# A change to a kernel

A Trainium2 kernel in raw Bass. Each change is traced through the code before it is run; then its result is given, and at the end why.

## The inputs

From the reference program:

~~~python
D_MODEL = 1024
BATCH = 1
SEQ = 256
DEPTH = 1
GLA_HEADS = 4
GLA_DK = 64
GLA_DV = 128
GLA_RANK = 16
GLA_TAU = 16.0
GLA_CHUNK = 64
MOBA_HEADS = 8
MOBA_HD = 64
MOBA_BLOCK = 256
MOBA_TOPK = 3
MOBA_QCHUNK = 64
ROPE_THETA = 10000.0
MIX_WIDTH = GLA_HEADS * GLA_DV + MOBA_HEADS * MOBA_HD
IN_SPLITS = (GLA_HEADS * GLA_DK, GLA_HEADS * GLA_DK, GLA_HEADS * GLA_DV, GLA_HEADS * GLA_DV,
             GLA_RANK, MOBA_HEADS * MOBA_HD, MOBA_HEADS * MOBA_HD, MOBA_HEADS * MOBA_HD)
IN_WIDTH = sum(IN_SPLITS)
PEER_HEADS = 8
PEER_NKEYS = 128
PEER_N = PEER_NKEYS * PEER_NKEYS
PEER_QDIM = 256
PEER_TOPK = 16
PEER_TOKCHUNK = 128
EPS = 1e-6
DEPTH_2 = 2
PLE_DIM = 256
BLOCK = 128
SB_HEADS = 8
SB_DIM = 64
SB_WIDTH = SB_HEADS * SB_DIM
HG_HEADS = 4
HG_DK = 128
HG_DV = 128
HG_QK = HG_HEADS * HG_DK
HG_V = HG_HEADS * HG_DV
HG_CHUNK = 64
AB_SPLITS = [SB_WIDTH] * 3 + [HG_QK] * 2 + [HG_V] * 2
AB_IN = sum(AB_SPLITS)
AB_OUT = SB_WIDTH + HG_V
SW_HEADS = 16
SW_KV_HEADS = 4
def setup_inputs(seed=0):
    out = dict(first_inputs(seed))
    for name, value in second_inputs(seed + 1).items():
        if name != "x":
            out[name + "_2"] = value
    return out
def setup_inputs(seed=0):
    import zlib
    import numpy as np
    out = dict(_drawn_inputs(seed))
    spreads = {}
    factors = {'gla_b_alpha': 2.838,
     'gla_out_norm_w': 4.944,
     'moba_q_norm_w': 8.0,
     'moba_k_norm_w': 8.0,
     'mix_scale': 5.554,
     'norm2_w': 25.589,
     'mix_norm_2': 3.925,
     'hg_out_norm_2': 7.07,
     'q_norm_2': 8.0,
     'k_norm_2': 8.0,
     'sinks_2': 64.0,
     'ffn_norm_2': 3.456,
     'ffn_conv_b_2': 3.612,
     'ple_norm_2': 64.0,
     'rel_bias_2': 4.992}
    for name, (base, spread) in spreads.items():
        noise = np.random.default_rng([zlib.crc32(name.encode()), seed]).standard_normal(out[name].shape)
        drawn = base * np.exp(spread * noise) if base else spread * noise
        out[name] = __import__('jax').numpy.asarray(drawn.astype(out[name].dtype))
    for name, factor in factors.items():
        out[name] = (out[name] * factor).astype(out[name].dtype)
    return out
~~~

## The kernel

This version passes the check below. Parts that the changes do not touch are left out, as marked.

~~~python
from contextlib import ExitStack
import numpy as np
import concourse.bass as bass
from concourse import mybir
F32 = mybir.dt.float32
F32R = mybir.dt.float32r
U32 = mybir.dt.uint32
ALU = mybir.AluOpType
ACT = mybir.ActivationFunctionType
AX = mybir.AxisListType.X
P = 128
D = 1024
S = 256
TT = S // P
KC = D // P
EPS = 1e-6
NEG = -1e30
GH, GDK, GDV, GRANK, CH = 4, 64, 128, 16, 64
HD = 64
# ... lines 20 to 25 left out
BANK = 512
# ... lines 27 to 49 left out
J, N = {}, {}
_at = 0
for _name, _n in PLAN:
    J[_name], N[_name] = _at, _n
# ... lines 54 to 73 left out
def shape_constants():
# ... lines 75 to 89 left out
    half = HD // 2
# ... lines 91 to 117 left out
def build(nc, a, out, at):
    ctx = ExitStack()
    with ctx:
        sems = {}
        def sem(name):
            if name not in sems:
                sems[name] = ctx.enter_context(nc.semaphore(name))
            return sems[name]
        def sb(name, shape, dt=F32):
            return ctx.enter_context(nc.sbuf_tensor(name, shape, dt))
        SLOT, HALF = 4096, 2048
        O_RAW, O_HI, O_LO, O_SCR, O_XN, O_X, O_T, O_PROJ, O_A, O_B, O_END = np.cumsum(
# ... lines 130 to 134 left out
        RAW = place("weights_raw", [P, 2 * SLOT], O_RAW)
# ... lines 136 to 139 left out
        XN = place("x_norm", [P, TT, D], O_XN)
        X = place("x_res", [P, TT, D], O_X)
# ... lines 142 to 148 left out
        HHI = place("hidden_hi", [P, FT, S], O_PROJ, F32R)
        HLO = place("hidden_lo", [P, FT, S], O_SCR, F32R)
# ... lines 151 to 154 left out
        B = place("work_b", [P, 4096], O_B)
        PHI = place("ple_hi", [P, 2, S], O_B + 1024, F32R)
        PLO = place("ple_lo", [P, 2, S], O_B + 1536, F32R)
        C = sb("consts", [P, sum(n for _, n in at.values())])
# ... lines 159 to 164 left out
        SS = sb("stats", [P, 120])
        PS = ctx.enter_context(nc.psum_tensor("ps", [P, 8, BANK], F32))
# ... lines 167 to 169 left out
        ident, cum, suf, incl, ones = (const(n) for n in ("ident", "cum", "suf", "incl", "ones"))
# ... lines 171 to 173 left out
        MIX_COL = {0: 56, 1: None, 2: None}
# ... lines 175 to 177 left out
        PAIRS = (0, 1, 2, 3)
        MIX_PAIRS = {0: PAIRS, 1: PAIRS, 2: PAIRS}
# ... lines 180 to 189 left out
        PT = A[:, 2048:4096].rearrange("p (b t) -> p b t", t=P)
# ... lines 191 to 199 left out
        OUTN = M2[:, 1024:2048].rearrange("p (t n) -> p t n", t=TT)
        SQ = M2[:, 2048:3072].rearrange("p (t n) -> p t n", t=TT)
# ... lines 202 to 218 left out
        VROW = B[0:72, 1200:1328]
# ... lines 220 to 281 left out
        pe_done, evac_done = sem("pe_done"), sem("evac_done")
        raw_loaded = [sem(f"raw_loaded{h}") for h in range(9)]
        hi_ready = [sem(f"hi_ready{h}") for h in range(5)]
        lo_ready = [sem(f"lo_ready{h}") for h in range(5)]
        xn_ready = [sem(f"xn_ready{t}") for t in range(TT)]
        pair_loaded = [sem(f"pair_loaded{n}") for n in range(TOPK)]
        last_v_loaded = [sem(f"last_v_loaded{k}") for k in range(4)]
        def cols512(m, c0, n=512):
# ... lines 290 to 297 left out
        RING = 4
        UP_BODIES = FT // RING
        def halves(n):
            return (2 * n, 2 * n + 1)
# ... lines 302 to 329 left out
        pieces, holder, raw_holder, uses, dmas = {}, [None] * 5, [None] * 9, [0] * 5, [0] * 9
# ... lines 331 to 361 left out
        def split_hi(eng, copy, name, n):
# ... lines 363 to 366 left out
            copy(w.hi[:, :], w.raw[:, :]).then_inc(hi_ready[w.h], 1)
        def split_lo(eng, name, n):
            w = pieces[name, n]
            eng.wait_ge(raw_loaded[w.r], w.landed)
            eng.wait_ge(hi_ready[w.h], w.count)
            eng.tensor_tensor(w.lo[:, :], w.raw[:, :], w.hi[:, :].bitcast(F32), ALU.subtract).then_inc(lo_ready[w.h], 1)
        def window_stats(block, t):
            ss, rs, n = ((8, 56, 8), (104, 72, 8), (40, 48, 4))[block]
# ... lines 375 to 379 left out
        def _(sp):
            def free(name, n):
                b = pieces[name, n].raw_before
                if b is not None:
                    sp.wait_ge(hi_ready[pieces[b].h], pieces[b].count)
                    sp.wait_ge(lo_ready[pieces[b].h], pieces[b].count)
            def load(name, n):
                w = pieces[name, n]
                free(name, n)
                sp.dma_start(part(w.raw, w.src.shape[1]), w.src).then_inc(raw_loaded[w.r], 16)
            sp.dma_start(C[:, 0:P], a["c_small"][:, 0:P]).then_inc(sem("ident_loaded"), 16)
            for t in range(TT):
                sp.dma_start(X[:, t, :], a["x"][0, t * P:(t + 1) * P, :]).then_inc(sem(f"x_loaded{t}"), 16)
# ... lines 393 to 408 left out
            for dst, src in ((LB_GAIN, a["gla_out_norm_w"]), (HG_GAIN, a["hg_out_norm_2"]), (QK_GAIN[0], a["moba_q_norm_w"]),
                             (QK_GAIN[1], a["moba_k_norm_w"]), (QK_GAIN[2], a["q_norm_2"]), (QK_GAIN[3], a["k_norm_2"]),
# ... lines 411 to 416 stand in the diff
                load("wout", p)
            sp.wait_ge(evac_done, END["relb"])
# ... lines 419 to 421 left out
            for p in halves(1):
# ... lines 423 to 430 left out
            sp.wait_ge(pe_done, END["subk_rest"])
            load("query", 5)
# ... lines 433 to 440 stand in the diff
            for p in halves(0):
                load("about", p)
            sp.wait_ge(pe_done, END["hg_L5"])
            sp.wait_ge(sem("h_bexp"), 1)
            for p in halves(1):
                load("about", p)
            def ffn_loads(l):
                def load_up(h, col):
                    src = up_w[l].rearrange("(c p) (g n) -> p c g n", p=P, g=2)
                    dst = RAW[:, h * HALF:(h + 1) * HALF].rearrange("p (c g n) -> p c g n", c=KC, g=2)
                    for g in range(2):
                        sp.dma_start(dst[:, :, g, :], src[:, :, g, bass.ds(col, P)]).then_inc(raw_loaded[h], 16)
# ... lines 453 to 457 left out
                with sp.Fori(1, UP_BODIES) as i:
                    for q in range(RING):
                        w = pieces[f"up{l}", q]
                        sp.wait_ge(hi_ready[w.h], i + (w.count - 1))
                        sp.wait_ge(lo_ready[w.h], i + (w.count - 1))
# ... lines 463 to 487 left out
            for t in range(TT):
                sp.wait_ge(sem("ple_added"), 2 * TT + 2 * t + 2)
                sp.dma_start(out[0, t * P:(t + 1) * P, :], X[:, t, :]).then_inc(sem("out_written"), 16)
# ... lines 491 to 501 stand in the diff
            def chunk_keys(keys, decay, width, part):
                pool.tensor_tensor(keys, part, decay, ALU.mult).then_inc(sem("keys_decayed"), 1)
# ... lines 504 to 506 left out
                    pool.tensor_tensor(KSC[:, c, 0:width], keys[:, c // 2], rows, ALU.mult).then_inc(sem("kst_ready"), 1)
            def gated_gain(gain, gates):
# ... lines 509 to 514 stand in the diff
            pool.wait_ge(sem("gain_loaded"), 16 * 8)
            pool.wait_ge(pe_done, J["conv"] + 1)
            for n in range(2):
# ... lines 518 to 532 left out
            pool.tensor_tensor(XN[:, 0], XN[:, 0], N2W, ALU.mult).then_inc(sem("tokens_scaled"), 1)
            split("query", 2)
            def hold(s, value):
                pool.wait_ge(sem(s), value)
                if not isinstance(value, int):
                    pool.sem_inc(sem("gather_holds"))
# ... lines 539 to 542 left out
            def query_split(n):
                w = pieces["query", n]
                pool.wait_ge(hi_ready[w.h], w.count)
                pool.wait_ge(lo_ready[w.h], w.count)
            def first_pairs():
                pool.wait_ge(sem("idx_ready"), 1)
                last_use = {6: 1, 7: 1, 10: 2, 12: 3, 4: 4, 5: 4, 8: 5, 11: 6, 13: 6, 9: 7, 14: 7}
                for n in (0, 1, 2, 3, 6, 7, 10, 12, 4, 5, 8, 11, 13, 9, 14, 15):
# ... lines 551 to 557 left out
                    elif n in last_use:
                        pool.wait_ge(*pieces["query", last_use[n]].used)
# ... lines 560 to 575 left out
            pool.wait_ge(sem("rows_summed"), 4 * UNITS - 4)
            for n in range(12, 16):
                gather(pair_buf[n][:, 0:D], a["peer_u"][0], 1, n, pair_loaded[n])
# ... lines 579 to 587 stand in the diff
            pool.wait_ge(sem("h_silu"), 2)
            gated_gain(HG_GAIN, proj_ab[:, :, 3072:3584])
            for l in range(2):
                for n in range(2, RING):
                    split(f"up{l}", n)
                def hidden(i, tiles):
                    for q in range(tiles):
                        pool.wait_ge(sem("silu_done"), i * RING + (FT * l + q + 1))
                        g, u = CT[:, q, 0:S], CT[:, q, S:2 * S]
                        hi = HHI[:, :, :].rearrange("p c t -> p (c t)")[:, bass.ds(i * (RING * S) + q * S, S)]
                        lo = HLO[:, :, :].rearrange("p c t -> p (c t)")[:, bass.ds(i * (RING * S) + q * S, S)]
                        pool.tensor_tensor(hi, g, u, ALU.mult).then_inc(sem("hidden_hi_ready"), 1)
# ... lines 600 to 602 left out
                        pool.tensor_tensor(lo, g, hi.bitcast(F32), ALU.subtract).then_inc(sem("hidden_ready"), 1)
# ... lines 604 to 620 left out
        def _(act):
# ... lines 622 to 627 left out
            def root(dst, src, n):
                root_no[0] += 1
                act.wait_ge(sem("sumsq_ready"), root_no[0])
                nc.scalar.activation(dst, src, ACT.Sqrt, bias=eps_col, scale=1.0 / n).then_inc(rstd, 1)
            def x_hi(j, col=None, pairs=PAIRS, jobs=(0, 1, 2, 3)):
                for n in jobs:
                    m = pairs[n]
                    act.wait_ge(pe_done, j + n + 1)
                    if col is None:
                        ins = act.copy(XHI[:, 2 * m:2 * m + 2, :], PS[:, (j + n) % 8, :].rearrange("p (c t) -> p c t", c=2))
                    for c in range(0 if col is None else 2):
                        f = 2 * m + c
                        ins = nc.scalar.activation(XHI[:, f, :], PS[:, (j + n) % 8, c * S:(c + 1) * S], ACT.Copy,
                                                   scale=VEC[:, col + f:col + f + 1])
                    ins.then_inc(sem("x_hi_ready"), 1)
# ... lines 643 to 645 left out
            def norm_root(k, t, first, second):
                xn = XN_PLE if k in (4, 7) else XN
                root_of = 2 * norm_no[t] + t + 1
                norm_no[t] += 1
                act.wait_ge(*first)
                nc.scalar.activation(xn[:, t, 0:BANK], X[:, t, 0:BANK], ACT.Square,
                                     accum_out=SS[:, 96 + 2 * t:97 + 2 * t]).then_inc(sem("squares"), 1)
                act.wait_ge(*second)
                nc.scalar.activation(xn[:, t, BANK:D], X[:, t, BANK:D], ACT.Square,
                                     accum_out=SS[:, 97 + 2 * t:98 + 2 * t]).then_inc(sem("squares"), 1)
                act.wait_ge(sem("squares"), 2 * root_of - 1)
                nc.scalar.activation(SS[:, 100 + t:101 + t], SS[:, 96 + 2 * t:97 + 2 * t], ACT.Identity, bias=eps_col,
                                     scale=1.0 / D).then_inc(sem("half_mean"), 1)
                act.wait_ge(sem("squares"), 2 * root_of)
                act.wait_ge(sem("half_mean"), root_of)
                nc.scalar.activation(SS[:, 2 + t:3 + t], SS[:, 97 + 2 * t:98 + 2 * t], ACT.Sqrt, bias=SS[:, 100 + t:101 + t],
                                     scale=1.0 / D).then_inc(sem("norm_root"), 1)
                roots[k, t] = root_of
                if k in LATE:
                    return
                act.wait_ge(sem("norm_rstd"), root_of)
                for m in range(2):
                    cols = slice(m * BANK, (m + 1) * BANK)
                    nc.scalar.activation(xn[:, t, cols], X[:, t, cols], ACT.Copy, scale=SS[:, 2 + t:3 + t]).then_inc(xn_ready[t], 1)
            def added(job):
                return (evac_done, job + 1)
            def norm_hi(k, t, parts=(0, 1)):
                for half in parts:
                    j = J[f"norm{k}_{t}"] + half
                    act.wait_ge(pe_done, j + 1)
                    for c in range(4):
                        f = 4 * half + c
                        col = NORM_COL[k] + f
                        ins = nc.scalar.activation(XHI[:, f, t * P:(t + 1) * P], PS[:, j % 8, c * P:(c + 1) * P], ACT.Copy,
                                                   scale=VEC[:, col:col + 1])
                    ins.then_inc(sem("norm_hi_ready"), 1)
            def split(name, n):
                split_hi(act, act.copy, name, n)
            eps_col = SS[:, 95:96]
            rows = [("norm1_w", 8), ("mix_norm_2", 16), ("ffn_norm_2", 16), ("ple_norm_2", 16), ("mix_scale", 8), ("norm2_w", 8)]
            r = 0
            for name, n in rows:
                act.dma_start(VROW[r:r + n, :], a[name].rearrange("l (c p) -> (l c) p", p=P)).then_inc(sem("vec_loaded"), 16)
# ... lines 689 to 700 stand in the diff
            for p in range(2, 6):
                split("win", p)
# ... lines 703 to 705 left out
            def moba_root(n):
                root(SS[:, 56 + 16 * n:72 + 16 * n], SS[:, 8 + 16 * n:24 + 16 * n], HD)
# ... lines 708 to 721 left out
            act.wait_ge(evac_done, tile_job("win", 4, 1) + 1)
# ... lines 723 to 736 left out
            def weights_out(j, t, u=None):
                for m in range(2 * (t + 1)):
                    act.wait_ge(pe_done, j + m + 1)
                    act.wait_ge(evac_done, j + m)
                    dst = PT[:, 4 * m:4 * m + 4, :] if u is None else window_weights(u, 4 * m, 4)
                    act.copy(dst, PS[:, (j + m) % 8, :].rearrange("p (b t) -> p b t", b=4)).then_inc(evac_done, 1)
            for p in halves(0):
# ... lines 744 to 747 left out
            weights_out(J["mb_P1"], 1)
            def mixed(k, second):
# ... lines 750 to 764 stand in the diff
                norm_hi(k, 0)
                for piece in between:
                    split(*piece)
                norm_root(k, 1, *(added(tile_job(name, n, 1)) for n in range(2)))
                norm_hi(k, 1)
            mixed(0, "wout")
# ... lines 771 to 774 left out
            for m in range(3):
                j = J["subk_rest"] + m
                act.wait_ge(pe_done, j + 1)
                act.copy(SKT[:, 4 * m + 4:4 * m + 8, :], PS[:, j % 8, :].rearrange("p (b t) -> p b t", b=4)).then_inc(evac_done, 1)
            act.wait_ge(sem("head_done"), 2)
            act.copy(HEAD[:, 1], PS[:, J["query_0"] % 8, 0:2 * P]).then_inc(sem("head_copied"), 1)
# ... lines 781 to 789 left out
            def score_cols(m):
# ... lines 791 to 794 left out
                act.copy(SCORE_HEADS[:, t0:TT, 2 * m * P:2 * (m + 1) * P],
                         PS[:, j % 8, 2 * P * t0:].rearrange("p (t n) -> p t n", n=2 * P)).then_inc(evac_done, 1)
# ... lines 797 to 834 left out
            act.wait_ge(lo_ready[pieces["query", 4].h], pieces["query", 4].count)
# ... lines 836 to 859 left out
            norm_root(2, 0, added(J["peer_0"]), added(J["peer_0"] + 1))
            act_unit(UNITS - 2, 0)
            norm_hi(2, 0)
            act_unit(UNITS - 1, 1, last=True)
            split("ab", 1)
            sqrt_table()
# ... lines 866 to 873 stand in the diff
                act.wait_ge(sem("sb_z"), 4 + 2 * n)
                nc.scalar.activation(t, z, ACT.Abs).then_inc(sem("sb_abs"), 1)
# ... lines 876 to 903 left out
            for n in range(3, 6):
                for m in range(2):
# ... lines 906 to 908 left out
                    nc.scalar.activation(hE[n][:, m * BANK:(m + 1) * BANK], PS[:, j % 8, :], ACT.Exp).then_inc(evac_done, 1)
            act.wait_ge(evac_done, END["ab_6b"])
            nc.scalar.activation(hg, hg, ACT.Silu).then_inc(sem("h_silu"), 1)
# ... lines 912 to 928 left out
                def step(i, tiles, more):
                    def silu(q):
                        act.wait_ge(evac_done, i * 2 * RING + (j0 + 2 * q + 2))
                        nc.scalar.activation(CT[:, q, 0:S], CT[:, q, 0:S], ACT.Silu).then_inc(sem("silu_done"), 1)
                    for q in range(tiles):
                        if more is None or i:
                            act.wait_ge(sem("hidden_ready"), i * RING + (FT * l + q + 1 - RING))
                        act.wait_ge(pe_done, i * 2 * RING + (j0 + 2 * q + 2))
                        summed = more is None or i or q >= 2
                        if summed:
                            for o, b in up_parts(j0, q):
                                ins = act.copy(o, b[:, :, S:2 * S])
                            ins.then_inc(sem("low_copied"), 1)
                        if more is None:
                            w = pieces[f"up{l}", q]
                            act.wait_ge(raw_loaded[w.h], i * 32 + (w.landed + 32))
                            act.copy(w.hi[:, :], w.raw[:, :]).then_inc(hi_ready[w.h], 1)
                        else:
                            split(*more[q])
                        if summed:
                            act.wait_ge(sem("up_summed"), i * RING + ((FT - 2) * l + q - 1))
                        for g in range(2):
                            ins = nc.scalar.activation(CT[:, q, g * S:(g + 1) * S], PS[:, (j0 + 2 * q + g) % 8, 0:S], ACT.Identity,
                                                       bias=CONV[:, l, bass.ds(i * RING + (3 * 2 * FT + g * FT + q), 1)],
                                                       scale=CONV[:, l, bass.ds(i * RING + (2 * 2 * FT + g * FT + q), 1)])
                        ins.then_inc(sem("tap2_done"), 1)
                        if q:
                            silu(q - 1)
                    silu(tiles - 1)
# ... lines 958 to 969 left out
                act.wait_ge(sem("norm_rstd"), roots[4 + 3 * l, t])
# ... lines 971 to 1049 left out
        def _(v):
            own, counts = [0], {}
            def step(ins, s=None, wait=True):
                s = s or "dve_chain"
                counts[s] = counts.get(s, 0) + 1
                ins.then_inc(sem(s), 1)
                if wait:
                    v.wait_ge(sem(s), counts[s])
            def bank(j):
                v.wait_ge(pe_done, j + 1)
                return PS[:, j % 8, :]
            def freed(ins, j, wait=False):
                ins.then_inc(evac_done, 1)
                if wait:
                    v.wait_ge(evac_done, j + 1)
            def bc(ap, n, axis=2):
                x = ap.unsqueeze(axis)
                shape = list(x.shape)
                shape[axis] = n
                return x.broadcast_to(shape)
            norm_no = [0]
            def reciprocal_root(dst, src):
                norm_no[0] += 1
                v.wait_ge(sem("root_done"), norm_no[0])
                step(nc.vector.reciprocal(dst, src))
# ... lines 1075 to 1109 left out
            def norm_rstd(t):
                rstd_no[0] += 1
                v.wait_ge(sem("norm_root"), rstd_no[0])
                nc.vector.reciprocal(SS[:, 2 + t:3 + t], SS[:, 2 + t:3 + t]).then_inc(sem("norm_rstd"), 1)
            def norm_lo(k, t, parts=(0, 1)):
                v.wait_ge(evac_done, J[f"norm{k}_{t}"])
                for half in parts:
                    j = J[f"norm{k}_{t}"] + half
                    src = bank(j)
                    norm_hi_no[0] += 1
                    v.wait_ge(sem("norm_hi_ready"), norm_hi_no[0])
                    for c in range(4):
                        f = 4 * half + c
                        col = NORM_COL[k] + f
                        ins = nc.vector.scalar_tensor_tensor(out=XLO[:, f, t * P:(t + 1) * P], in0=src[:, c * P:(c + 1) * P],
                                                             scalar=VEC[:, col:col + 1],
                                                             in1=XHI[:, f, t * P:(t + 1) * P].bitcast(F32),
                                                             op0=ALU.mult, op1=ALU.subtract)
                    freed(ins, j)
# ... lines 1129 to 1146 left out
            def residual_norm(k, name, behind=None, last=None):
# ... lines 1148 to 1151 left out
                norm_lo(k, 0)
                if behind:
                    split_lo(v, *behind)
                residual(tile_job(name, 1, 1), 1, 1)
                norm_rstd(1)
                if last:
# ... lines 1158 to 1169 stand in the diff
                                    ALU.subtract).then_inc(sem("gr_lo_ready"), 1)
            def early_tables():
                freed(nc.vector.tensor_copy(GRT, bank(J["gr"])[0:GRANK, 0:S]), J["gr"])
                freed(nc.vector.tensor_copy(CONV[:, :, :], bank(J["conv"])[:, 0:8 * 2 * FT].rearrange("p (l n) -> p l n", l=2)),
                      J["conv"])
                v.wait_ge(sem("rel_loaded"), 48)
                freed(nc.vector.tensor_tensor(BROW, bank(J["relb"])[0:SWH, 0:384], OUTSIDE, ALU.add), J["relb"], wait=True)
                v.wait_ge(sem("const_loaded"), 16)
                v.wait_ge(sem("gain_loaded"), 16 * 8)
            half = HD // 2
            def head_norms(view, n, ss, rs, gain, rope=None, ready=None, waiting=None, between=None):
# ... lines 1181 to 1188 left out
                for t in range(TT):
# ... lines 1190 to 1203 left out
                    step(nc.vector.tensor_tensor(x1, x1c, x2s, ALU.subtract), wait=False)
# ... lines 1205 to 1212 left out
            def gla_gate():
# ... lines 1214 to 1217 left out
                freed(ins, J["alpha"], wait=True)
# ... lines 1219 to 1223 left out
            def gla_sums():
                freed(nc.vector.tensor_copy(gB_, bank(J["gla_cum"])), J["gla_cum"])
                freed(nc.vector.tensor_copy(gS, bank(J["gla_cum"] + 1)), J["gla_cum"] + 1)
                freed(nc.vector.tensor_copy(gDECR, bank(J["gla_dec"])[:, 0:8]), J["gla_dec"], wait=True)
            def queries_splits():
                for p in halves(3):
                    split_lo(v, "win", p)
# ... lines 1231 to 1248 stand in the diff
                att_no[0] += 1
                per = BANK // cols
                st = ATT(u)
                v.wait_ge(evac_done, j)
                for m in range(8 // per):
                    src = bank(j + m).rearrange("p (h s) -> p h s", h=per)
                    d = PB[u % 2][:, m * BANK:(m + 1) * BANK].rearrange("p (h s) -> p h s", h=per)
# ... lines 1256 to 1336 left out
            first = PS[:, J["score_first"] % 8, :]
# ... lines 1338 to 1462 left out
            v.sem_inc(sem("rows_summed"))
# ... lines 1464 to 1482 left out
            norm_lo(2, 0)
            vec_unit(UNITS - 1, 1, finish=False, start=False)
            v.wait_ge(sem("weights_ready"), 4 * UNITS)
            for k in range(4):
                v.wait_ge(last_v_loaded[k], 16)
                step(nc.vector.scalar_tensor_tensor(out=X[:, 1, :], in0=pair_buf[12 + k][:, D:2 * D], scalar=r_wt[:, 1, k:k + 1],
# ... lines 1489 to 1496 stand in the diff
            def h_abs():
                step(nc.vector.scalar_tensor_tensor(out=hLN, in0=hf, scalar=-1.0, in1=hf, op0=ALU.mult, op1=ALU.max), "h_abs")
            def h_log_f():
                v.wait_ge(sem("h_log"), 2)
                step(nc.vector.scalar_tensor_tensor(out=hf, in0=hf, scalar=0.0, in1=hLN, op0=ALU.min, op1=ALU.subtract), "h_logf")
# ... lines 1502 to 1504 left out
            def relative(n):
                L, bt, e, _, _ = level(n)
                ref = bt[:, :, L - 1:L].broadcast_to([P, 4 * S // (2 * L), 2 * L])
                step(nc.vector.tensor_tensor(e, bt, ref, ALU.subtract), "h_rel")
            def operands(n):
                L, _, e, qv, kv = level(n)
# ... lines 1511 to 1526 left out
            def sb_logits():
                at_add = at["before_add"][0]
                for m in range(6):
                    j = J["sb_Z"] + m
                    heads, cols = (2, S) if m < 4 else (4, P)
                    add = bc(C[:, at_add:at_add + cols], heads, 1)
                    z, src = (x.rearrange("p (h t) -> p h t", h=heads) for x in (A[:, m * BANK:(m + 1) * BANK], bank(j)))
                    freed(nc.vector.scalar_tensor_tensor(out=z, in0=src, scalar=HD ** -0.5, in1=add, op0=ALU.mult, op1=ALU.add), j, True)
                    v.sem_inc(sem("sb_z"))
# ... lines 1536 to 1590 left out
            operands(5)
            mask_level(4)
            mask_level(5)
# ... lines 1594 to 1602 stand in the diff
                norm_lo(k, 1)
                j0 = J[f"up{l}"]
                def conv(i, tiles, more):
                    for q in range(tiles):
# ... lines 1607 to 1611 left out
                        if more is None:
                            w = pieces[f"up{l}", (q - 1) % RING]
                            v.wait_ge(hi_ready[w.h], i + (w.count + (1 if q else 0)))
                            nc.vector.tensor_tensor(w.lo[:, :], w.raw[:, :], w.hi[:, :].bitcast(F32),
                                                    ALU.subtract).then_inc(lo_ready[w.h], 1)
# ... lines 1617 to 1671 left out
                    v.wait_ge(sem("norm_rstd"), rstd_no[0])
            vec_ffn(0, 3, "about")
            vec_ple(0, 4)
            def window_norm(block, t, ready=None, between=None):
# ... lines 1676 to 1678 left out
                ss, rs = window_stats(block, t)
                step(nc.vector.tensor_tensor(sq, x, x, ALU.mult))
                step(nc.vector.tensor_reduce(ss, sq, AX, ALU.add), "sumsq_ready")
# ... lines 1682 to 1712 left out
            first = att_no[0]
# ... lines 1714 to 1743 left out
        def _(pe):
            def bank(j):
                if j >= 8:
                    pe.wait_ge(evac_done, j - 7)
                return PS[:, j % 8, :]
            def spin(j, n, cols=S):
                b = bank(j)
                for _ in range(n):
                    pe.matmul(b[:, 0:cols], ident, C[:, 0:cols], start=True, stop=True)
            def transposes(j, blocks):
                b = bank(j)
                for n, src in enumerate(blocks):
                    ins = pe.transpose(b[:, n * P:(n + 1) * P], src, ident)
                ins.then_inc(pe_done, 1)
            def mixed_T(k, attended, recurrences):
                if k:
                    pe.wait_ge(evac_done, attended)
# ... lines 1761 to 1767 stand in the diff
                    transposes(J[f"mix{k}"] + n, [XN[:, t, (2 * m + c) * P:(2 * m + c + 1) * P] for c in range(2) for t in range(TT)])
            xn_no = [0, 0]
            def norm_T(k, t):
                xn = X if k in LATE else XN
                for half in range(2):
                    if k == 0:
                        pe.wait_ge(sem(f"x_loaded{t}"), 16)
                    elif k == 5:
                        pe.wait_ge(sem("ple_added"), 2 * t + half + 1)
                    elif k in LATE:
                        pe.wait_ge(evac_done, J[{2: "peer", 4: "down0", 7: "down1"}[k] + f"_{t}"] + half + 1)
                    else:
                        xn_no[t] += 1
                        pe.wait_ge(xn_ready[t], xn_no[t])
                    transposes(J[f"norm{k}_{t}"] + half, [xn[:, t, (4 * half + c) * P:(4 * half + c + 1) * P] for c in range(4)])
# ... lines 1783 to 1790 left out
                return bass.AP(x.tensor, x.offset, [list(x.ap[0]), [O_B + 2048 - O_T, 2], [1, S]])
            def split_weights(name, n, c):
# ... lines 1793 to 1799 stand in the diff
                    if half and between:
                        between()
                    if x_ready[half] is not None:
# ... lines 1803 to 1808 stand in the diff
                    ins.then_inc(pe_done, 1)
            def normed(k, t):
                return J[f"norm{k}_{t}"] + 1, J[f"norm{k}_{t}"] + 2
            def dense_chunk(name, n):
                for t in range(TT):
                    dense_tile(name, n, t)
            def residual_dense(name, k, ready, behind=None, between=None, behind_norm=None, idle=0):
# ... lines 1816 to 1825 left out
                norm_T(k, 0)
                dense_tile(name, 1, 1)
                if behind:
                    behind()
                spin(J[f"norm{k}_1"], idle)
                norm_T(k, 1)
# ... lines 1832 to 1844 stand in the diff
            for c in range(KC):
                ins = product(b[0:GRANK, 0:S], (gr_hi[:, c, :], gr_lo[:, c, :]), xs(c, slice(0, S)), c == 0, c == KC - 1)
            ins.then_inc(pe_done, 1)
            pe.wait_ge(sem("conv_loaded"), 16 * 6)
            for n in range(4):
                ins = pe.transpose(bank(J["conv"])[:, n * 4 * FT:(n + 1) * 4 * FT], CROW[n][:, :], ident[0:4 * FT, 0:4 * FT])
# ... lines 1851 to 1853 left out
            dense_tile("win", 1, 0)
# ... lines 1855 to 1859 left out
            dense_tile("win", 1, 1)
# ... lines 1861 to 1876 left out
            def updates(j, count, kcols, values):
                for c in range(3):
                    pe.wait_ge(sem("kst_ready"), 3 * count + c + 1)
# ... lines 1880 to 1883 left out
            def outputs(j, count, values, queries):
                pe.wait_ge(sem("state_ready"), count + 1)
# ... lines 1886 to 1931 left out
            dense_tile("win", 5, 0)
# ... lines 1933 to 1936 left out
            dense_tile("win", 5, 1)
# ... lines 1938 to 1960 left out
            def head_tokens(t, j):
                hi, lo = split_weights("query", 0, KC)
# ... lines 1963 to 1985 left out
            def queries(m):
                hi, lo = split_weights("query", m, KC)
# ... lines 1988 to 2026 left out
            for t in range(TT):
# ... lines 2028 to 2037 left out
                if t:
                    norm_T(2, 0)
                    sum_rows(UNITS - 2, t)
                    sum_rows(UNITS - 1, t, True)
                for acc in accs:
                    pe.matmul(acc[:, 0:P], zeros, ident, start=False, stop=True, skip_group_check=True).then_inc(pe_done, 1)
# ... lines 2044 to 2052 stand in the diff
            dense_tile("ab", 2, 0)
            pe.wait_ge(evac_done, END["ab_1"])
            qk_T(J["sb_T"], columns(proj_ab, 0, 8))
            dense_tile("ab", 2, 1)
# ... lines 2057 to 2071 left out
            dense_tile("ab", 5, 0)
# ... lines 2073 to 2081 left out
            dense_tile("ab", 5, 1)
            dense_tile("ab", 6, 0)
# ... lines 2084 to 2098 left out
            dense_tile("ab", 6, 1)
# ... lines 2100 to 2154 left out
            def up_tokens(l, p, t):
                hi, lo = split_weights(f"up{l}", p, KC)
# ... lines 2157 to 2171 left out
            def ffn(l, k, ple):
                j0 = J[f"up{l}"]
                def up_tiles(i, tiles, first=0, inside=None):
                    for q in range(first, tiles):
                        w = pieces[f"up{l}", q]
                        pe.wait_ge(lo_ready[w.h], i + w.count)
                        hi, lo = (part(t, KC).rearrange("p c (g n) -> p c g n", g=2) for t in (w.hi, w.lo))
# ... lines 2179 to 2199 left out
                def down_tile(n, t):
                    pe.wait_ge(sem("hidden_ready"), FT * l + 2 * n + 2)
                    hi, lo = split_weights(f"down{l}", n, 2)
# ... lines 2203 to 2223 left out
            def ple(l, k):
# ... lines 2225 to 2229 left out
                def proj(t):
                    hi, lo = split_weights(f"proj{l}", 0, 2)
# ... lines 2232 to 2318 left out
~~~

## The check

Each version is built for the chip and then run in the instruction-level simulator with its race detector on. The run must end, and the outputs must be finite and agree with the reference within bounds. A version can fail by a data race, a semaphore race, a deadlock, NaN or inf, wrong values, a read of memory that it has not written, or a refusal by the build. The simulator fills memory that was never written with NaN and refuses most reads of bytes that still belong to an earlier tile.

## Change 1, to the kernel above

~~~diff
--- before.py
+++ after.py
@@ -411,6 +411,7 @@
                              (ALB[:, :], a["gla_b_alpha"]), (SINK[:, :], a["sinks_2"])):
                 sp.dma_start(dst, src[0].partition_broadcast(P)).then_inc(sem("gain_loaded"), 16)
             sp.dma_start(SCR[:, 3328:4096], a["c_levels"][:, 0:6 * P]).then_inc(sem("levels_loaded"), 16)
+            sp.wait_ge(sem("win_low_half"), 2)
             for p in range(4, 12):
                 load("win", p)
             for p in halves(0):
@@ -433,8 +434,10 @@
             sp.wait_ge(sem("rows_summed"), 4 * UNITS - 3)
             for p in halves(0):
                 load("ab", p)
-            sp.wait_ge(last_v_loaded[3], 16)
+            sp.wait_ge(last_v_loaded[0], 16)
             for p in range(2, 14):
+                if p == 5:
+                    sp.wait_ge(sem("ab_low_half"), 1)
                 load("ab", p)
             sp.wait_ge(sem("h_logf"), 1)
             sp.dma_start(SCR[:, 2048:2048 + 3 * P], a["c_levels"][:, 6 * P:9 * P]).then_inc(sem("spans_loaded"), 16)
@@ -491,11 +494,11 @@
             sp.wait_ge(sem("out_written"), 16 * TT)
         @block.gpsimd
         def _(pool):
-            def split(name, n):
+            def split(name, n, first=0):
                 w = pieces[name, n]
                 pool.wait_ge(raw_loaded[w.r], w.landed)
                 pool.wait_ge(hi_ready[w.h], w.count)
-                for c0 in range(0, HALF, BANK):
+                for c0 in range(first, HALF, BANK):
                     c = slice(c0, c0 + BANK)
                     ins = pool.tensor_tensor(w.lo[:, c], w.raw[:, c], w.hi[:, c].bitcast(F32), ALU.subtract)
                 ins.then_inc(lo_ready[w.h], 1)
@@ -509,6 +512,14 @@
                 for t in range(TT):
                     g4 = gates[:, t].rearrange("p (h n) -> p h n", n=GDV)
                     pool.tensor_tensor(g4, g4, gain.unsqueeze(1).broadcast_to([P, 4, GDV]), ALU.mult).then_inc(sem("gates_gained"), 1)
+            for p in halves(0):
+                w = pieces["win", p]
+                pool.wait_ge(raw_loaded[w.r], w.landed)
+                pool.wait_ge(hi_ready[w.h], w.count)
+                for c0 in range(HALF // 2, HALF, BANK):
+                    c = slice(c0, c0 + BANK)
+                    ins = pool.tensor_tensor(w.lo[:, c], w.raw[:, c], w.hi[:, c].bitcast(F32), ALU.subtract)
+                ins.then_inc(sem("win_low_half"), 1)
             for p in halves(1):
                 split("win", p)
             pool.wait_ge(sem("const_loaded"), 16)
@@ -579,9 +590,10 @@
             for n in range(12, 16):
                 gather(pair_buf[n][:, D:2 * D], a["peer_v"][0], 1, n, last_v_loaded[n - 12])
             split("ab", 0)
+            split("ab", 1, HALF // 2)
             pool.wait_ge(sem("rows_summed"), 4 * UNITS - 1)
             pool.wait_ge(sem("rows_added"), 4)
-            for p in (2, 3, 5, 7, 9, 11, 13):
+            for p in (2, 5, 7, 9, 11, 13):
                 split("ab", p)
             pool.wait_ge(sem("h_sufexp"), 1)
             chunk_keys(hKST, hSF, 512, hKK)
@@ -689,12 +701,13 @@
                 r += n
             act.wait_ge(sem("eps_ready"), 1)
             sqrt_table()
-            for t in range(TT):
-                norm_root(0, t, (sem(f"x_loaded{t}"), 16), (sem(f"x_loaded{t}"), 16))
+            norm_root(0, 0, (sem("x_loaded0"), 16), (sem("x_loaded0"), 16))
+            split("win", 0)
             act.wait_ge(evac_done, END["vecs"])
-            for half in range(2):
-                norm_hi(0, 0, (half,))
-                split("win", half)
+            norm_hi(0, 0, (0,))
+            split("win", 1)
+            norm_hi(0, 0, (1,))
+            norm_root(0, 1, (sem("x_loaded1"), 16), (sem("x_loaded1"), 16))
             norm_hi(0, 1)
             act.wait_ge(sem("gr_loaded"), 32)
             act.copy(W_GR_HI[:, :], SCR[:, 2048:2048 + KC * GRANK]).then_inc(sem("gr_hi_ready"), 1)
@@ -750,15 +763,16 @@
                 sqrt_table()
                 if k == 0:
                     root(SS[:, 16:24], SS[:, 8:16], GDV)
-                x_hi(J[f"mix{k}"], MIX_COL[k], MIX_PAIRS[k], (0, 1))
-                if k:
-                    root(SS[:, 16:24], SS[:, 8:16], GDV)
-                    for p in halves(1):
-                        split(second, p)
-                x_hi(J[f"mix{k}"], MIX_COL[k], MIX_PAIRS[k], (2, 3))
-                if not k:
-                    for p in halves(1):
-                        split(second, p)
+                for t in range(TT if k else 0):
+                    j = J["hg_O"] + t
+                    act.wait_ge(pe_done, j + 1)
+                    nc.scalar.activation(SQ[:, t], PS[:, j % 8, :], ACT.Square).then_inc(sem("head_squares"), 1)
+                    if t:
+                        x_hi(J[f"mix{k}"], MIX_COL[k], MIX_PAIRS[k], (0, 1))
+                    root(SS[:, 16 + 4 * t:20 + 4 * t], SS[:, 8 + 4 * t:12 + 4 * t], GDV)
+                x_hi(J[f"mix{k}"], MIX_COL[k], MIX_PAIRS[k], (2, 3) if k else PAIRS)
+                for p in halves(1):
+                    split(second, p)
             def residual_norm(k, name, between):
                 sqrt_table()
                 norm_root(k, 0, *(added(tile_job(name, n, 0)) for n in range(2)))
@@ -866,8 +880,9 @@
             act.wait_ge(sem("rows_summed"), 4 * UNITS - 1)
             split("ab", 2)
             norm_hi(2, 1)
+            split("ab", 3)
             norm_root(2, 1, added(J["peer_1"]), added(J["peer_1"] + 1))
-            for p in range(3, 10):
+            for p in range(4, 10):
                 split("ab", p)
             hq, hf, hg = proj_ab[:, :, 1536:2048], proj_ab[:, :, 2048:2560], proj_ab[:, :, 3072:3584]
             for n, (z, t) in enumerate(((ZL0, L0), (Z1, L1))):
@@ -1158,12 +1173,16 @@
                     split_lo(v, *last)
             step(nc.vector.memset(SS[:, 95:96], EPS), "eps_ready")
             freed(nc.vector.tensor_copy(VEC[:, :], bank(J["vecs"])[:, 0:72]), J["vecs"], wait=True)
-            for t in range(TT):
-                norm_rstd(t)
+            norm_rstd(0)
+            low = slice(0, HALF // 2)
+            for half in range(2):
+                w = pieces["win", half]
+                v.wait_ge(raw_loaded[w.r], w.landed)
+                v.wait_ge(hi_ready[w.h], w.count)
+                nc.vector.tensor_tensor(w.lo[:, low], w.raw[:, low], w.hi[:, low].bitcast(F32), ALU.subtract).then_inc(lo_ready[w.h], 1)
+                norm_lo(0, 0, (half,))
+            norm_rstd(1)
             v.wait_ge(sem("norm_rstd"), rstd_no[0])
-            for half in range(2):
-                norm_lo(0, 0, (half,))
-                split_lo(v, "win", half)
             norm_lo(0, 1)
             v.wait_ge(sem("gr_hi_ready"), 1)
             nc.vector.tensor_tensor(W_GR_LO[:, :], SCR[:, 2048:2048 + KC * GRANK], W_GR_HI[:, :].bitcast(F32),
@@ -1231,18 +1250,25 @@
             def moba_queries():
                 gla_log_gate()
                 moba_qk(0, waiting=queries_splits)
-            def head_norm(first_job, gates, dst, between=None):
+            def head_norm(first_job, gates, dst):
                 for t in range(TT):
                     freed(nc.vector.tensor_copy(OUTN[:, t], bank(first_job + t)), first_job + t, True)
                     step(nc.vector.tensor_tensor(SQ[:, t], OUTN[:, t], OUTN[:, t], ALU.mult), wait=(t == 1))
-                    if between and t == 0:
-                        between()
                 step(nc.vector.tensor_reduce(SS[:, 8:16], SQ.rearrange("p t (h n) -> p (t h) n", n=GDV), AX, ALU.add), "sumsq_ready")
                 step(nc.vector.tensor_tensor(OUTN, OUTN, gates, ALU.mult))
                 reciprocal_root(SS[:, 16:24], SS[:, 16:24])
                 for t in range(TT):
                     o4, d4 = (x[:, t].rearrange("p (h n) -> p h n", n=GDV) for x in (OUTN, dst))
                     step(nc.vector.tensor_tensor(d4, o4, bc(SS[:, 16 + 4 * t:20 + 4 * t], GDV), ALU.mult), "mixed", t == 1)
+            def hgrn_norm():
+                for t in range(TT):
+                    j, ss, rs = J["hg_O"] + t, SS[:, 8 + 4 * t:12 + 4 * t], SS[:, 16 + 4 * t:20 + 4 * t]
+                    v.wait_ge(sem("head_squares"), t + 1)
+                    step(nc.vector.tensor_reduce(ss, SQ[:, t].rearrange("p (h n) -> p h n", n=GDV), AX, ALU.add), "sumsq_ready")
+                    freed(nc.vector.tensor_tensor(OUTN[:, t], bank(j), hg[:, t], ALU.mult), j, True)
+                    reciprocal_root(rs, rs)
+                    o4, d4 = (x.rearrange("p (h n) -> p h n", n=GDV) for x in (OUTN[:, t], XN[:, t, 512:1024]))
+                    step(nc.vector.tensor_tensor(d4, o4, bc(rs, GDV), ALU.mult), "mixed", t == 1)
             att_no = [0]
             def logits(j, t, add, sink=None):
                 u, cols = att_no[0], (t + 1) * P
@@ -1489,8 +1515,12 @@
                                                     in1=X[:, 1, :], op0=ALU.mult, op1=ALU.add), "rows_added")
             for m in range(2):
                 residual(J["peer_1"] + m, 1, m)
-            split_lo(v, "ab", 1)
+            w = pieces["ab", 1]
+            v.wait_ge(hi_ready[w.h], w.count)
+            low = slice(0, HALF // 2)
+            nc.vector.tensor_tensor(w.lo[:, low], w.raw[:, low], w.hi[:, low].bitcast(F32), ALU.subtract).then_inc(sem("ab_low_half"), 1)
             norm_lo(2, 1)
+            split_lo(v, "ab", 3)
             norm_rstd(1)
             v.wait_ge(sem("norm_rstd"), rstd_no[0])
             hq, hf, hi, hg = (proj_ab[:, :, 1536 + 512 * n:2048 + 512 * n] for n in range(4))
@@ -1594,9 +1624,9 @@
             v.sem_inc(sem("state_ready"))
             split_lo(v, "about", 0)
             v.wait_ge(sem("gates_gained"), 2 * TT)
-            head_norm(J["hg_O"], hg, XN[:, :, 512:1024], lambda: split_lo(v, "about", 1))
+            hgrn_norm()
             x_lo(J["mix1"])
-            for p in halves(1):
+            for p in range(1, 4):
                 split_lo(v, "about", p)
             def vec_ffn(l, k, name):
                 residual_norm(k, name, (f"up{l}", 0), (f"up{l}", 1))
@@ -1761,7 +1791,7 @@
                 for n, m in enumerate(MIX_PAIRS[k]):
                     if n == (2 if k else 0) and recurrences:
                         if k:
-                            spin(J[f"mix{k}"] + n, 9)
+                            spin(J[f"mix{k}"] + n, 4)
                         pe.wait_ge(sem("mixed"), TT * recurrences)
                     if k == 0 and n == 2:
                         pe.wait_ge(evac_done, attended)
@@ -1793,7 +1823,7 @@
                 w = pieces[name, n]
                 pe.wait_ge(lo_ready[w.h], w.count)
                 return part(w.hi, c), part(w.lo, c)
-            def dense_tile(name, n, t, x_ready=(None, None), between=None, parts=(0, 1)):
+            def dense_tile(name, n, t, x_ready=(None, None), between=None, parts=(0, 1), low_half=None):
                 j = tile_job(name, n, t)
                 b = bank(j) if 0 in parts else PS[:, j % 8, :]
                 for half in parts:
@@ -1803,6 +1833,8 @@
                         pe.wait_ge(evac_done, x_ready[half])
                     hi, lo = split_weights(name, 2 * n + half, 4)
                     for c in range(4):
+                        if low_half and c == 2:
+                            pe.wait_ge(low_half, half + 1)
                         f = 4 * half + c
                         ins = product(b, xs(f, slice(t * P, (t + 1) * P)), (hi[:, c, :], lo[:, c, :]), f == 0, f == KC - 1)
                 if 1 in parts:
@@ -1832,13 +1864,16 @@
                 if behind_norm:
                     behind_norm()
             pe.wait_ge(sem("ident_loaded"), 16)
+            for t in range(TT):
+                pe.wait_ge(sem(f"x_loaded{t}"), 16)
+                for c in range(KC):
+                    b = PS[:, J[f"norm0_{t}"] + c // 4, :]
+                    pe.transpose(b[:, c % 4 * P:(c % 4 + 1) * P], X[:, t, c * P:(c + 1) * P], ident)
             pe.wait_ge(sem("vec_loaded"), 16 * 6)
-            pe.transpose(PS[:, J["vecs"], 0:72], VROW[0:72, :], ident[0:72, 0:72]).then_inc(pe_done, 1)
+            pe.transpose(PS[:, J["vecs"], 0:72], VROW[0:72, :], ident[0:72, 0:72]).then_inc(pe_done, 1 + 2 * TT)
+            spin(J["win"], 14, P)
             for t in range(TT):
-                norm_T(0, t)
-            spin(J["win"], 8, P)
-            for t in range(TT):
-                dense_tile("win", 0, t, normed(0, t))
+                dense_tile("win", 0, t, normed(0, t), low_half=sem("win_low_half"))
             b = bank(J["gr"])
             pe.wait_ge(sem("gr_lo_ready"), 1)
             gr_hi, gr_lo = (x[:, :].rearrange("p (c n) -> p c n", c=KC) for x in (W_GR_HI, W_GR_LO))
@@ -2044,9 +2079,10 @@
             j = tile_job("ab", 0, 0)
             spin(j, 8)
             dense_tile("ab", 0, 0, normed(2, 0), parts=(0,))
-            for _ in range(8):
+            for _ in range(6):
                 pe.matmul(PS[:, j % 8, 0:S], zeros, C[:, 0:S], start=False, stop=False, skip_group_check=True)
             norm_T(2, 1)
+            pe.wait_ge(sem("ab_low_half"), 1)
             dense_tile("ab", 0, 0, normed(2, 0), parts=(1,))
             dense_tile("ab", 0, 1, normed(2, 1))
             dense_chunk("ab", 1)
~~~

### Trace

1. Hunks in order.
- SP: new wait `win_low_half` ≥ 2 before the loads of `win` 4..11.
- SP: `last_v_loaded[3]` becomes `[0]` before the loads of `ab` 2..13; wait `ab_low_half` ≥ 1 before `ab` 5.
- Pool `split`: parameter `first`.
- Pool: columns 1024..2047 of `w.lo` for `win` 0, 1; increments `win_low_half`.
- Pool: `split("ab", 1, HALF // 2)` added; `ab` 3 dropped.
- ACT start: reordered `norm_root`, `split("win")`, `norm_hi`.
- ACT `mixed`: for k ≠ 0, Square of bank `hg_O`+t into `SQ[:, t]`, `head_squares`, one `root` per t; `wout` splits for k = 0 stay last.
- ACT: `split("ab", 3)` moved before `norm_root(2, 1)`.
- DVE start: columns 0..1023 of `win` lo, `lo_ready`; `norm_rstd(1)` moved later.
- DVE: `head_norm` loses `between`; new `hgrn_norm` (`SS` 8..23, `OUTN`, `XN[:, t, 512:1024]`, `mixed`).
- DVE: low half of `ab` 1 with `ab_low_half`; `split_lo(v, "ab", 3)`.
- DVE: `hgrn_norm()`; `about` 1 split moved after `x_lo`.
- PE: spin 9 → 4; `dense_tile` gets `low_half`; `norm0` transposes inlined before the `vecs` transpose, `pe_done` += 5; spin 8 → 14; zero matmuls 8 → 6; wait `ab_low_half`.

2. `pe_done` at the start. Before: `vecs` +1, then four `norm0` jobs +1 each, total 5. After: one increment of 1 + 2·2 = 5 on the last transpose. The Trainium skill, "TensorE: Matmul & The Clock Gate", states that matmuls complete in program order, so the increment covers the 16 earlier transposes. Waits for 1..5 are met by that single increment. Banks are indexed `J["norm0_t"] + c // 4` without `% 8`; the unmodded `PS[:, J["vecs"]]` and the total of 5 put these jobs in 0..4. Five distinct banks, in bounds.

3. ACT and DVE at the start, run by hand. ACT `norm_root(0, 0)`: `root_of` = 1; `norm_T` reads `X` for k = 0, consistent with k in `LATE`, so it returns after `norm_root` = 1. DVE: copy of `VEC` (waits `pe_done` ≥ 1, `evac_done` → 1), `norm_rstd(0)`. ACT `split("win", 0)`, wait `evac_done`, `norm_hi(0,0,(0,))` → `norm_hi_ready` 1, `split("win", 1)`, `norm_hi` → 2, `norm_root(0, 1)` (`root_of` 2), `norm_hi(0, 1)` → 3, 4. DVE: low `win` 0, `norm_lo` half 0 (`evac_done` 2), low `win` 1, half 1 (3), `norm_rstd(1)`, `norm_lo(0, 1)` (4, 5). Every DVE wait names an ACT instruction that needs nothing later on DVE. No cycle arises.

4. `win` 0, 1 lo split between DVE and Pool. The columns are disjoint. `lo_ready` still gets one increment per piece. PE: `part(w.lo, 4)` gives 512 columns per c, so c = 0, 1 lie in 0..1023 (covered by `lo_ready`) and c = 2, 3 in 1024..2047, behind `pe.wait_ge(low_half, half + 1)`. Pool increments 1 for p = 0 and 2 for p = 1, matching half + 1. Do raw reuses respect Pool's read? `free` no longer covers it, but `sp.wait_ge(sem("win_low_half"), 2)` precedes loads 4..11. A later ACT overwrite of the hi slot follows PE's use, which followed Pool's. Closed.

5. `ab` 1. Pool writes the high half and increments `lo_ready`; DVE writes the low half and increments `ab_low_half`. PE waits `ab_low_half` ≥ 1 before `parts=(1,)`, and `split_weights` waits `lo_ready`. DVE drops the `raw_loaded` wait; `split_hi` takes its waits in lines left out, and its copy reads the raw bytes, so `hi_ready` follows the load. Cycle check: DVE increments `ab_low_half` after ACT `split("ab", 1)`, needing only loads 0, 1; `norm_T(2, 1)` precedes PE's wait and `norm_lo(2, 1)` follows DVE's increment. The raw slot of `ab` 1 is guarded at p = 5 only; which piece reuses that slot is set in lines left out. A stride of four raw halves gives 1 → 5.

6. `ab` 3 on DVE. Order: ACT `norm_hi(2, 1)`, `split("ab", 3)`, `norm_root(2, 1)`; DVE `norm_lo(2, 1)`, `split_lo("ab", 3)`, `norm_rstd(1)`. Each DVE wait is on an earlier ACT line. SP reaches load 3 before its wait at p = 5. The pool's `rows_added` wait is replaced by DVE's own chain, since `step(..., "rows_added")` waits for completion before these lines, and its `rows_summed` wait by the `pe_done` waits of `residual(J["peer_1"] + m, 1, m)`.

7. `last_v_loaded[3]` → `[0]`. Before, loads of `ab` 2..13 followed the completion of the last gather. Now the loads of `ab` 2..4 follow, of the `last_v_loaded` gathers, only the one into `pair_buf[12][:, D:2*D]`; from p = 5 on the wait for `ab_low_half` still puts them behind DVE's waits for all four. What could collide? A load into `RAW` against pair buffers placed there: gathers 13..15 may still be writing. But DVE reads `pair_buf[12 + k]` for all four k with `rows_added`, and the old SP wait did not follow those reads; a `RAW` overlap with buffers 12..15's second half would already have been unordered. So at most the wait guards earlier users of other buffers, such as the row reads that Pool waited for before issuing. Pool issues gather 12 after the line left out just above the v loop and after `rows_summed` ≥ 4·UNITS − 4; SP also waits `rows_summed` ≥ 4·UNITS − 3 itself. No wait is printed between gathers n = 12 and 15, so Pool's knowledge at issue is the same for `[0]` and `[3]`. Waits inside `gather` and the placement of `pair_buf` are left out. The printed lines show no lost order.

8. `hgrn_norm`, t = 0. ACT waits `pe_done` ≥ j+1, reads bank j, writes `SQ[:, 0]`, `head_squares` 1. DVE waits 1, reduces into `SS` 8..11 (`sumsq_ready`, waited), then reads bank j after ACT finished with it: no collision of the kind the Trainium skill, "PSUM — Partial Sum Buffer", warns of. One PSUM input only. `freed(..., True)` waits. ACT `root` writes `SS` 16..19; DVE reciprocal, then the product, `mixed` +1. t = 1: ACT squares bank j+1, `x_hi` jobs 0, 1, `root` 20..23. Root numbering: one root becomes two on ACT, and DVE issues two `sumsq_ready` and two `reciprocal_root`; the counters stay paired. `mixed` gains 2 as before. Values: (out·gate)·rstd(out), unchanged.

9. Cycle through `x_hi` (0, 1)? It waits `pe_done` ≥ `mix1`+1, +2. PE jobs n = 0, 1 come before the `mixed` wait at n = 2 and wait `evac_done` ≥ `attended` and ≥ j−7. In the passing order these jobs preceded the only root as well, while `head_norm` freed both `hg_O` banks before that root. Now bank j+1 is freed after `root` t = 0 and before the t = 1 reciprocal; ACT issues `root` t = 0 and square t = 1 before `x_hi`. Both frees are reachable, so no cycle.

10. Who used `SQ` before ACT's new write? `SQ` is `M2[:, 2048:3072]`, formerly written by DVE, ordered by DVE's own waits. ACT's only new wait before its first Square is `pe_done` ≥ `hg_O`+1. `outputs` waits `state_ready`, which DVE raises by `v.sem_inc` after `mask_level(5)`; earlier DVE steps are waited. Between that and `hgrn_norm` DVE runs only `split_lo("about", 0)` and the `gates_gained` wait. Pool's `gated_gain` touches `proj_ab` only. PE readers of `M2` before `hg_O` complete in order. Aliases of those bytes are left out. `head_squares` counts t + 1 holds if `mixed` runs with k ≠ 0 once; `hgrn_norm` is called once, and other callers are left out.

11. `about` 1 moved after `x_lo`: its lo is needed only by the dense after the mix. ACT's splits of `about` 2, 3 now follow `x_hi` (2, 3), and DVE splits them after `x_lo`. Consistent. Spin counts change timing only.

12. Weighing. No certain fault appears. The riskiest new accesses are ACT's write of `SQ`, closed by `act.wait_ge(pe_done, j + 1)` through `state_ready`, and the earlier `ab` loads of step 7. The residual risk is a data race there. The version should pass.

Verdict before the run: it passes the check (chance of passing: 66 in 100).

### Result

The version passed the check. It also gave the right result on a Trainium2 chip.

## Why change 1 passed

A near version failed with a data race:

~~~text
PsumBankConflict: PSUM bank conflict (core 0): Activation READ(ps) and the earlier DVE READ(ps) both use PSUM bank 3, partitions 0-31, and nothing orders them: the earlier instruction is DVE instruction #1263 and engine Activation is only synchronized with DVE instructions through #1261.
Prior Instruction I-4682 : DVE TensorTensor wait:S[pe_done]>=156 out=[dt.float32@expert_rows_52_set+21504:[[24576, 128], [1, 512]]] in=[dt.float32@ps_set+1536:[[4096, 128], [1, 512]], dt.float32@proj_59_set+3072:[[7168, 128], [1, 512]]] op=AluOpType.mult  update:S[dve_chain]++1
[cut]
~~~

From that version to this one:

~~~diff
--- before.py
+++ after.py
@@ -1264,8 +1264,7 @@
                 for t in range(TT):
                     j, ss, rs = J["hg_O"] + t, SS[:, 8 + 4 * t:12 + 4 * t], SS[:, 16 + 4 * t:20 + 4 * t]
-                    step(nc.vector.tensor_tensor(OUTN[:, t], bank(j), hg[:, t], ALU.mult))
                     v.wait_ge(sem("head_squares"), t + 1)
-                    v.sem_inc(evac_done)
                     step(nc.vector.tensor_reduce(ss, SQ[:, t].rearrange("p (h n) -> p h n", n=GDV), AX, ALU.add), "sumsq_ready")
+                    freed(nc.vector.tensor_tensor(OUTN[:, t], bank(j), hg[:, t], ALU.mult), j, True)
                     reciprocal_root(rs, rs)
                     o4, d4 = (x.rearrange("p (h n) -> p h n", n=GDV) for x in (OUTN[:, t], XN[:, t, 512:1024]))
~~~

The weakest place is the `hg_O` bank, which the change gives two readers. ACT squares `PS[:, j % 8, :]` and DVE multiplies `bank(j)` by `hg[:, t]`. Each read waits for `pe_done` ≥ j + 1, which orders it behind the matmuls but not behind the other reader. Before the change, the printed lines gave that bank only DVE's copy in `head_norm`.

The rule comes from the Trainium skill, "PSUM — Partial Sum Buffer": two engines on one bank × quadrant at once collide, read against read included. The message agrees.

In `hgrn_norm`, `v.wait_ge(sem("head_squares"), t + 1)` stands before the product. `head_squares` rises when the Square completes, so DVE reads second. Its `freed(..., j, True)` then releases the bank after both readers.

The near version issued `step(nc.vector.tensor_tensor(OUTN[:, t], bank(j), hg[:, t], ALU.mult))` ahead of that wait. I-4682 is that product for t = 0. It waits `pe_done>=156`, so j = 155 and 155 % 8 = 3. Offset 1536 = 3 · 512 is bank 3, and proj offset 3072 is `hg[:, 0]`. The ACT read is cut from the message; it is likely the Square of the same bank, which had no wait on DVE. The near version on a chip: not run.

The trace in hindsight. Step 8 decided it: DVE waits for `head_squares`, then reads bank j after ACT has finished with it, the order the near version lacked. Step 12 ranked the `SQ` write and the `ab` loads as riskiest and omitted this bank.

Step 10 is false in "`gated_gain` touches `proj_ab` only": it also reads `gain`, here `HG_GAIN`. Step 7 is false in "the line left out just above the v loop": the lines there are printed, the `rows_summed` wait and the `peer_u` gathers. Step 3 is too broad in "Every DVE wait names an ACT instruction", and step 6 in "Each DVE wait is on an earlier ACT line": DVE also waits there on `raw_loaded` and `pe_done`, which SP's loads and PE raise; no cycle follows from these waits.

Steps resting on left-out lines or a guess include 2 (jobs 0..4), 3 (`LATE`), 4 (hi slot reuse), 5 (raw slot 1 → 5), 6 (the `pe_done` waits of `residual`), 7 (`pair_buf` placement) and 10 ("earlier DVE steps are waited", aliases of `SQ`). The pass settles these for the race detector: none was reported as a race.

To carry over. When a change adds an ACT read of a PSUM bank × quadrant that DVE also reads, check that one read is ordered behind the other's completion, for example by a wait on its completion semaphore, and that the bank is released only after the later one; a shared wait on `pe_done` does not order the two.
